# A change to a kernel

A Trainium2 kernel in Tile. Each change is traced through the code before it is run; then its result is given, and at the end why.

## The inputs

From the reference program:

~~~python
D_MODEL = 1024
BATCH = 1
SEQ = 256
DEPTH = 2
SSM_WIDTH = D_MODEL // 4
SSM_GROUP = 16
SSM_GROUPS = SSM_WIDTH // SSM_GROUP
SSM_STATE = 64
HEAD_DIM = 64
DSA_HEADS = (3 * D_MODEL // 8) // HEAD_DIM
DSA_WIDTH = DSA_HEADS * HEAD_DIM
DSA_LATENT = 2 * HEAD_DIM
IDX_HEADS = 4
IDX_DIM = 64
TOPK_MAX = 256
FOX_HEADS = (3 * D_MODEL // 8) // HEAD_DIM
FOX_WIDTH = FOX_HEADS * HEAD_DIM
REL_BUCKETS = 32
REL_MAX_EXACT = 16
REL_MAX_DIST = 128
FFN_HIDDEN = 2816
BLOCK_Q = 128
EPS = 1e-6
NEG = -1e30
IN_SPLITS = (SSM_WIDTH, DSA_WIDTH, DSA_LATENT, IDX_HEADS * IDX_DIM, IDX_DIM, IDX_HEADS,
             FOX_WIDTH, FOX_WIDTH, FOX_WIDTH, FOX_HEADS, D_MODEL, D_MODEL, D_MODEL)
IN_WIDTH = sum(IN_SPLITS)
kernel_name = 'hybrid_s5_dsa_fox_gated_block'
~~~

The reference program's inputs, by name, type and shape:

~~~text
x: float32 [1, 256, 1024]
ffn1_norm: float32 [2, 1024]
ffn1_w_gate: float32 [2, 1024, 2816]
ffn1_w_up: float32 [2, 1024, 2816]
ffn1_w_down: float32 [2, 2816, 1024]
mix_norm: float32 [2, 1024]
w_in: float32 [2, 1024, 5322]
ssm_lambda_re: float32 [2, 16, 64]
ssm_lambda_im: float32 [2, 16, 64]
ssm_log_dt: float32 [2, 16]
ssm_b_re: float32 [2, 16, 64, 16]
ssm_b_im: float32 [2, 16, 64, 16]
ssm_c_re: float32 [2, 16, 16, 64]
ssm_c_im: float32 [2, 16, 16, 64]
ssm_d: float32 [2, 256]
ssm_w_glu: float32 [2, 256, 512]
dsa_kv_norm: float32 [2, 128]
dsa_w_uk: float32 [2, 128, 64]
dsa_w_uv: float32 [2, 128, 64]
rel_bias: float32 [32, 6]
fox_b_f: float32 [2, 6]
w_branch_ssm: float32 [2, 256, 1024]
w_branch_dsa: float32 [2, 384, 1024]
w_branch_fox: float32 [2, 384, 1024]
w_out: float32 [2, 1024, 1024]
ffn2_norm: float32 [2, 1024]
ffn2_w_gate: float32 [2, 1024, 2816]
ffn2_w_up: float32 [2, 1024, 2816]
ffn2_w_down: float32 [2, 2816, 1024]
final_norm: float32 [1024]
~~~

## The kernel

This version passes the check below. Parts that the changes do not touch are left out, as marked.

~~~python
import math
from contextlib import ExitStack
import numpy as np
import concourse.bass as bass
import concourse.tile as tile
from concourse import mybir
F32 = mybir.dt.float32
F32R = mybir.dt.float32r
I32 = mybir.dt.int32
AF = mybir.ActivationFunctionType
OP = mybir.AluOpType
AX = mybir.AxisListType
PSUM = bass.MemoryType.PSUM
DRAM = bass.MemoryType.DRAM
P = 128
T = 256
D = 1024
KT = D // P
F = 2816
FK = F // P
L = 2
H = 6
HD = 64
TOPK = 64
NEG = -1e30
EPS = 1e-6
MAGIC = 12582912.0
U0, QB0, X0, QC0, V0, G0 = 0, 256, 640, 1092, 1860, 2250
CKV, QI, KI, WI, XW = 0, 128, 384, 448, 452
FC, VW = 384, 390
C_FFN1, C_MIX, C_FFN2, C_KV, C_D, C_LRE, C_LIM, C_DT, C_N = 0, 16, 32, 48, 50, 66, 82, 98, 114
SB, CH, NB = 4, 32, T // 4
ORDER = [("gate", "dsa", 0), ("gate", "dsa", 1), ("gate", "fox", 0), ("gate", "fox", 1), ("gate", "ssm", 0),
         ("branch", "dsa", 0), ("branch", "fox", 0), ("gate", "ssm", 1),
         ("glu", "ssm", 0), ("branch", "dsa", 1), ("branch", "ssm", 0), ("branch", "fox", 1), ("branch", "ssm", 1)]
GATE = {"ssm": 0, "dsa": 1, "fox": 2}
BRANCH_K = {"ssm": 2, "dsa": 3, "fox": 3}
WARM = 9
RAW_BUFS = 4
HI_AHEAD, LO_AHEAD = 4, 3
HI_FORCE, LO_FORCE = 2, 1
LATENCY, SAME = 0.2, 0.13
TICK, BACKLOG, PREP, EAGER = 1.5, 1.25, 0.0, -0.5
FEED, PACE = 0.3, 25.0
LAST = 8
T_BANKS = 4
def f_chunks():
    return [(c, min(512, F - c)) for c in range(0, F, 512)]
def plan(a):
    units = []
    def add(w, k0, nk, c0, n):
        k = k0
        while k < k0 + nk:
            m = min(2 if len(units) > 1 else 1, k0 + nk - k)
            units.append((w[k * P:(k + m) * P, c0:c0 + n].rearrange("(k p) c -> p k c", p=P), m, n))
            k += m
    def ffn(l, which):
        wg, wu, wd = (a[f"{which}_w_{n}"][l] for n in ("gate", "up", "down"))
        for i, (c0, n) in enumerate(f_chunks()):
            order = [(wg, 0), (wu, 0), (wg, 4), (wu, 4)] if i == 0 else [(wg, 0), (wg, 4), (wu, 0), (wu, 4)]
            for w, k0 in order:
                add(w, k0, 4, c0, n)
        for d in range(2):
            for k0 in range(0, FK, 4):
                add(wd, k0, min(4, FK - k0), d * 512, 512)
    def mix(l):
        w = a["w_in"][l]
        for k0 in (0, 4):
            add(w, k0, 4, X0, XW)
            add(w, k0, 4, U0, 256)
        for c0, n in ((V0, VW), (QC0, 512), (QC0 + 512, 256), (QB0, 384)):
            for k0 in (0, 4):
                add(w, k0, 4, c0, n)
        for kind, name, d in ORDER:
            if kind == "gate":
                for k0 in (0, 4):
                    add(w, k0, 4, G0 + GATE[name] * D + d * 512, 512)
            elif kind == "glu":
                add(a["ssm_w_glu"][l], 0, 2, 0, 512)
            else:
                add(a[f"w_branch_{name}"][l], 0, BRANCH_K[name], d * 512, 512)
        for k0 in (0, 4):
            for d in range(2):
                add(a["w_out"][l], k0, 4, d * 512, 512)
    for l in range(L):
        ffn(l, "ffn1")
        mix(l)
        ffn(l, "ffn2")
    return units
class Clock:
    def __init__(self):
        self.t = dict.fromkeys(("pe", "dve", "act", "pool", "dma"), 0.0)
        self.done = {}
        self.held = {"dve": [], "pool": []}
    def ready(self, ap, eng=None):
        t, by = self.done.get(ap.tensor.name, (0.0, eng))
        return t + (SAME if by == eng else LATENCY)
    def put(self, eng, cost, outs, ins, shared=False):
        start = max([self.t[eng]] + [self.ready(x, eng) for x in ins])
        if shared:
            for a, b in self.held["pool" if eng == "dve" else "dve"]:
                if a <= start < b:
                    start = b
            self.held[eng] = self.held[eng][-8:] + [(start, start + cost)]
        self.t[eng] = start + cost
        for x in outs:
            done = start + cost + (1.8 if eng == "dma" else 0)
            self.done[x.tensor.name] = max(self.done.get(x.tensor.name, (0.0, eng)), (done, eng))
    def after(self, eng, t):
        self.t[eng] = max(self.t[eng], t)
    def late(self, eng, cost, out, src):
        self.t[eng] += 1.0
        self.done[out.tensor.name] = max(self.t[eng], self.ready(src)) + cost + 3.0, "dma"
    @staticmethod
    def cost(eng, op, out, aps, kw):
        n = 1
        for d in out.shape[1:]:
            n *= d
        if eng == "pe":
            if op == "transpose":
                return 0.107
            if aps[1].dtype == F32:
                return (1 if aps[1].shape[0] > HD else 0.5) * (0.01 + max(n, out.shape[0]) / 600)
            return 0.0135 + max(n / 2400, out.shape[0] / 1200)
        scalars = sum(x.shape[1:] == (1,) or list(x.shape[1:]) == [1] for x in aps[2:])
        if eng == "act":
            return 0.2 + n / 1205 + 0.03 * scalars
        if eng == "pool":
            return 0.16 + n * (2.2e-3 if op == "tensor_tensor" else 3.4e-3 if scalars else 0.8e-3 if op == "memset" else 2e-3)
        if op == "tensor_tensor_reduce":
            scalars = 0
        if op in ("max", "match_replace"):
            n = max(x.shape[-1] for x in aps)
        if op == "tensor_tensor_scan":
            return 0.155 + n * 2e-3
        fast = op in ("tensor_scalar", "tensor_copy", "memset") and not any("ps_" in x.tensor.name for x in aps) and n > 128
        return 0.155 + n * (0.52e-3 if fast else 1.04e-3) + (0.06 * scalars if n > 16 else 0)
    @staticmethod
    def shared(eng, op, aps):
        if eng == "pool":
            return op != "memset"
        ins = [x for x in aps[1:] if "ps_" not in x.tensor.name and x.shape[1:] != (1,) and list(x.shape[1:]) != [1]]
        fast = op in ("tensor_scalar", "tensor_copy") and len(ins) == len(aps) - 1 and "ps_" not in aps[0].tensor.name
        return eng == "dve" and (fast or len(ins) > 1)
class Engine:
    def __init__(self, eng, name, clock):
        self.eng, self.name, self.clock = eng, name, clock
    def __getattr__(self, op):
        f = getattr(self.eng, op)
        def call(*args, **kw):
            aps = [x for x in list(args) + list(kw.values()) if isinstance(x, bass.AP)]
            if op == "dma_start":
# ... lines 153 to 155 left out
                if self.name == "sp":
                    self.clock.put("dma", n / 360e3, aps[:1], aps[1:])
                else:
                    self.clock.late(self.name, n / 360e3, aps[0], aps[1])
            elif aps:
                outs = aps[:1] + [x for k, x in kw.items() if k == "accum_out"]
                if op == "tensor_tensor_reduce":
                    outs.append(aps[-1])
                self.clock.put(self.name, Clock.cost(self.name, op, aps[0], aps, kw), outs, aps[1:],
                               Clock.shared(self.name, op, aps))
            return f(*args, **kw)
        return call
class Engines:
    def __init__(self, nc, clock):
        self.tensor = Engine(nc.tensor, "pe", clock)
        self.vector = Engine(nc.vector, "dve", clock)
        self.scalar = Engine(nc.scalar, "act", clock)
        self.gpsimd = Engine(nc.gpsimd, "pool", clock)
        self.sync = Engine(nc.sync, "sp", clock)
BANK = "bank"
class Trunk:
    def __init__(self, ctx, tc, a, out):
        self.clock = Clock()
        self.tc, self.nc, self.a, self.out = tc, Engines(tc.nc, self.clock), a, out
        self.ctx = ctx
        nc = self.nc
        pool = lambda **kw: ctx.enter_context(tc.tile_pool(**kw))
        self.const = pool(name="const", bufs=1, side="right")
        self.rawp = pool(name="raw", bufs=RAW_BUFS, side="right")
        self.small = pool(name="small", bufs=2, side="right")
        self.hpool = pool(name="h", bufs=1, side="left")
        self.piecep = pool(name="piece", bufs=1, side="left")
        self.accp = pool(name="acc", bufs=4, space=PSUM)
        self.tp = pool(name="tps", bufs=T_BANKS, space=PSUM)
        self.dram = pool(name="scratch", bufs=2, space=DRAM)
        self.tlive, self.tcount = {}, 0
        self.bg, self.wait, self.rank, self.due, self.backlog = [], {}, {}, {}, {}
        self.units = plan(a)
        self.raw, self.split_tiles, self.freed = {}, {}, {}
        self.n_dma = self.n_hi = self.n_lo = self.n_used = 0
    def bank_free(self, n=1):
        return all(self.tcount - T_BANKS + k not in self.tlive for k in range(n))
    def talloc(self):
        i = self.tcount
        assert self.bank_free(), "a scratch bank is still held"
        self.tcount += 1
        t = self.tp.tile([P, 512], F32, tag="t", name="ps_t")
        self.tlive[i] = t
        return i, t
    def bank(self):
        yield BANK
        return self.talloc()
    def banks(self):
        yield lambda: self.bank_free(2)
        return self.talloc(), self.talloc()
    def tfree(self, i):
        del self.tlive[i]
    def spawn(self, gen, rank=0, backlog=BACKLOG):
        self.rank[gen] = rank
        self.wait[gen] = None
        self.due[gen], self.backlog[gen] = math.inf, backlog
        self.bg.append(gen)
        return gen
    def urgency(self, g):
        return self.rank[g] if self.clock.t["pe"] < self.due[g] else 0
    def step(self, g):
        self.now = g
        try:
            self.wait[g] = next(g)
        except StopIteration:
            self.bg.remove(g)
    def blocked(self, g):
        w = self.wait[g]
        if w is BANK:
            return not self.bank_free()
        return not w() if callable(w) else w in self.bg
    def when(self, g):
        w = self.wait[g]
        return self.clock.ready(w) if isinstance(w, bass.AP) else 0.0
    def feed(self):
        now, ready = self.clock.t["pe"] + FEED, self.clock.ready
        while self.n_hi < min(self.n_used + HI_AHEAD, self.n_dma) and ready(self.raw[self.n_hi]) <= now:
            self.feed_hi(self.n_hi + 1)
        while self.n_lo < min(self.n_used + LO_AHEAD, self.n_hi) and ready(self.split_tiles[self.n_lo]) <= now:
            self.feed_lo(self.n_lo + 1)
    def tick(self):
        t = self.clock.t
        now = t["pe"]
        while t["pe"] < now + TICK:
            self.feed()
            for g in sorted(self.bg, key=self.urgency):
                if not self.blocked(g) and self.when(g) <= t["pe"] + EAGER and max(t["dve"], t["act"]) <= now + self.backlog[g]:
                    self.step(g)
                    break
            else:
                return
    def finish(self, *gens):
        while any(g in self.bg for g in gens):
            left = [g for g in gens if g in self.bg and not self.blocked(g)]
            left += [g for g in self.bg if g not in gens and not self.blocked(g)]
            assert left, "no generator can go on"
            self.step(min(left, key=lambda g: (g not in gens, self.when(g))))
    def feed_dma(self, upto):
        while self.n_dma < min(upto, len(self.units)):
            ap, nk, n = self.units[self.n_dma]
            t = self.rawp.tile([P, 2, 512], F32, tag="raw", name="raw")
            self.clock.after("dma", self.freed.get(self.n_dma - RAW_BUFS, 0.0))
            self.nc.sync.dma_start(t[:, :nk, :n], ap)
            self.raw[self.n_dma] = t
            self.n_dma += 1
    def feed_hi(self, upto):
        while self.n_hi < min(upto, len(self.units)):
            i = self.n_hi
            _, nk, n = self.units[i]
            self.feed_dma(i + 1)
            hi = self.piecep.tile([P, 2, 512], F32R, tag="hi", name="hi", bufs=HI_AHEAD + 1)
            self.nc.scalar.activation(hi[:, :nk, :n], self.raw[i][:, :nk, :n], AF.Copy)
            self.split_tiles[i] = hi
            self.n_hi += 1
    def feed_lo(self, upto):
        nc = self.nc
        while self.n_lo < min(upto, len(self.units)):
            i = self.n_lo
            _, nk, n = self.units[i]
            self.feed_hi(i + 1)
            src, hi = self.raw.pop(i)[:, :nk, :n], self.split_tiles[i]
            lo = self.piecep.tile([P, 2, 512], F32R, tag="lo", name="lo", bufs=LO_AHEAD + 1)
            nc.vector.tensor_tensor(lo[:, :nk, :n], src, hi[:, :nk, :n].bitcast(F32), op=OP.subtract)
            self.split_tiles[i] = (hi, lo)
            self.freed[i] = self.clock.ready(lo)
            self.n_lo += 1
            self.feed_dma(i + 1 + RAW_BUFS)
    def weights(self, nk, n):
        done = 0
        while done < nk:
            i = self.n_used
            _, m, w = self.units[i]
            assert w == n and done + m <= nk
            self.n_used += 1
            self.feed_lo(i + 1 + LO_FORCE)
            self.feed_hi(i + 1 + HI_FORCE)
            hi, lo = self.split_tiles.pop(i)
            for j in range(m):
                yield done + j, hi[:, j, :n], lo[:, j, :n]
                self.tick()
            done += m
    def acc(self, n=2):
        return [self.accp.tile([P, 512], F32, tag="acc", name="ps_acc") for _ in range(n)]
    def mm_tok(self, ps, xs, k0, nk, n, first, last):
        mm = self.nc.tensor.matmul
        for k, hi, lo in self.weights(nk, n):
            k += k0
            xh, xl = xs(k)
            for t in range(2):
                c = slice(t * P, t * P + P)
                mm(ps[t][:, :n], xh[:, c], hi, start=k == first, stop=False)
                mm(ps[t][:, :n], xh[:, c], lo, start=False, stop=False)
                mm(ps[t][:, :n], xl[:, c], hi, start=False, stop=k == last)
                if t == 0:
                    self.tick()
    def mm_col(self, ps, xs, k0, nk, n, first, last):
        mm = self.nc.tensor.matmul
        for k, hi, lo in self.weights(nk, n):
            k += k0
            xh, xl = xs(k)
            for i in range(n // P):
                c = slice(i * P, i * P + P)
                o = ps[i // 2][:, (i % 2) * T:(i % 2) * T + T]
                mm(o, hi[:, c], xh, start=k == first and i % 2 == 0, stop=False, skip_group_check=True)
                mm(o, hi[:, c], xl, start=False, stop=False, skip_group_check=True)
                mm(o, lo[:, c], xh, start=False, stop=k == last, skip_group_check=True)
                if i == 1:
                    self.tick()
    def hx(self, k):
        hi, lo = self.hT[k // 4]
        return hi[:, k % 4], lo[:, k % 4]
    def ts(self, o, i, s1, s2=None, op0=OP.mult, op1=None, eng=None):
        eng = eng or self.nc.vector
        if op1 is None:
            eng.tensor_scalar(o, i, s1, None, op0=op0)
        else:
            eng.tensor_scalar(o, i, s1, s2, op0=op0, op1=op1)
    def scale_rows(self, o, i, s):
        if self.clock.t["act"] < self.clock.t["dve"]:
            self.nc.scalar.activation(o, i, AF.Copy, scale=s)
        else:
            self.ts(o, i, s)
    def copy(self, o, i):
        if self.clock.t["act"] < self.clock.t["dve"]:
            self.nc.scalar.activation(o, i, AF.Copy)
        else:
            self.nc.vector.tensor_copy(o, i)
    def rsqrt(self, y, v):
        w = v.shape[1]
        m = self.small.tile([P, 2], F32, tag="rsqm", name="rsqm")[:, :w]
        t = self.small.tile([P, 2], F32, tag="rsqt", name="rsqt")[:, :w]
        self.ts(y.bitcast(I32), v.bitcast(I32), -0.5, 1597463007.0, OP.mult, OP.add)
        self.ts(m, v, -0.5)
        c = [slice(i, i + 1) for i in range(w)]
        for n in range(3):
            for i in c:
                self.ts(t[:, i], y[:, i], y[:, i], m[:, i], OP.mult, OP.mult)
            for i in c:
                self.ts(y[:, i], t[:, i], 1.5, y[:, i], OP.add, OP.mult)
    def poly(self, q, z, coefs, slow=False):
        self.ts(q, z, coefs[0])
        for i, c in enumerate(coefs[1:]):
            if slow or i % 3 == 2:
                yield q if slow else None
            self.nc.vector.scalar_tensor_tensor(q, q, float(c), z, op0=OP.add, op1=OP.mult)
# ... lines 366 to 404 left out
    def squares(self, src, ch, ss, ts=(0, 1)):
        for t in ts:
            j = self.small.tile([P, 512], F32, tag="junk", name="junk", bufs=1)
            self.nc.scalar.activation(j, src[:, t, ch * 512:ch * 512 + 512], AF.Square, accum_out=ss[:, t, ch:ch + 1])
        if ch == 0:
            self.ts(ss[:, :, 0], ss[:, :, 0], 1.0 / D, EPS, OP.mult, OP.add)
    def rstd_of(self, ss):
        v = self.small.tile([P, 2], F32, tag="var", name="var")
        r = self.small.tile([P, 2], F32, tag="rstd", name="rstd")
        self.nc.vector.scalar_tensor_tensor(v, ss[:, :, 1], 1.0 / D, ss[:, :, 0], op0=OP.mult, op1=OP.add)
        self.rsqrt(r, v)
        return r
    def norm_T(self, src, gcol, hT):
        nc = self.nc
        hi, lo = hT
# ... lines 420 to 441 left out
    def new_hT(self, ch):
        return tuple(self.hpool.tile([P, 4, T], F32R, tag=f"h{ch}{n}", name=f"h{ch}{n}") for n in "hl")
# ... lines 444 to 459 left out
    def last_chunk(self, ps, xs):
        nc, x, y = self.nc, self.x, self.y
        mm = nc.tensor.matmul
        tiles = list(self.weights(LAST, 512))
# ... lines 464 to 473 left out
        for t in range(2):
# ... lines 475 to 477 left out
            v = self.small.tile([P, 2], F32, tag="var", name="var")[:, :1]
            r = self.small.tile([P, 2], F32, tag="rstd", name="rstd")[:, :1]
# ... lines 480 to 485 left out
    def new_ss(self):
        self.ss = self.small.tile([P, 2, 2], F32, tag="ss", name="ss")
        self.nexthT = [None, None]
    def ffn(self, nxt):
# ... lines 490 to 493 left out
        with tc.tile_pool(name="ffn", bufs=1, side="left") as pool:
            ath = pool.tile([P, FK, T], F32R, name="ath")
            atl = pool.tile([P, FK, T], F32R, name="atl")
            rstd = None
            pend = None
            def up_T(act, k0, nk):
                yield act
                for b in range(0, nk, 2):
# ... lines 502 to 512 left out
            for ci, (c0, n) in enumerate(f_chunks()):
# ... lines 514 to 529 left out
                s = pool.tile([P, 2, 512], F32, tag="s", name="s")
                act = pool.tile([P, 2, 512], F32, tag="act", name="act", bufs=2)
# ... lines 532 to 539 left out
                for t in range(2):
                    nc.vector.scalar_tensor_tensor(act[:, t, :n], pu[t][:, :n], rstd[:, t:t + 1], s[:, t, :n],
                                                   op0=OP.mult, op1=OP.mult)
                if pend:
                    self.finish(pend)
                pend = self.spawn(up_T(act, c0 // P, n // P), -1)
            ax = lambda k: (ath[:, k], atl[:, k])
            gens = []
            for d in range(2):
                ps = self.acc()
                last = nxt is None and d == 1
                for k0 in range(0, FK - LAST if last else FK, 2):
                    if d == 0 and k0 + 2 > FK - 2:
                        self.finish(pend)
                    self.mm_tok(ps, ax, k0, 2, 512, 0, FK - 1)
# ... lines 555 to 559 left out
    def mix(self, l, nxt):
# ... lines 561 to 565 left out
        with tc.tile_pool(name="mix", bufs=1, side="left") as pool:
            self.mp = pool
            self.wuk = pool.tile([P, P], F32, name="wuk")
            self.wuv = pool.tile([P, HD], F32, name="wuv")
            self.bf = pool.tile([P, H], F32, name="bf")
# ... lines 571 to 581 left out
            rhalf = pool.tile([P, 2], F32, name="rhalf")
            self.ts(rhalf, rstd, 0.5)
            diag = pool.tile([P, 2, P], F32, tag="kd", name="diag")
# ... lines 585 to 589 left out
            rb = pool.tile([P, 2, 384], F32, tag="bm", name="rb")
            rb, rb8 = rb[:, 0, :T], rb[:, 1, :T]
            nc.vector.tensor_copy(rb, ps[:, :T])
            self.ts(rb8, rb, 0.125)
            self.tfree(i)
            xs = pool.tile([P, 2, XW], F32, tag="bl1", name="xs")
            for t in range(2):
                nc.scalar.activation(xs[:, t], px[t][:, :XW], AF.Copy, scale=rstd[:, t:t + 1])
            self.mm_col(pu, self.hx, 4, 4, 256, 0, 7)
            uT = pool.tile([P, 2, T], F32, tag="t1", name="uT")
            self.scaled(uT, [pu[0]], rb, 2)
            self.rows_read = self.qk_read = False
            gen_x = self.spawn(self.indexer(l, xs), 2)
            gen_s = self.spawn(self.ssm(l, uT), 4)
            vs = pool.tile([P, 2, VW], F32, name="vs")
            pv = self.acc()
            for k0 in (0, 4):
                self.mm_tok(pv, self.hx, k0, 4, VW, 0, 7)
            for t in range(2):
                nc.scalar.activation(vs[:, t], pv[t][:, :VW], AF.Copy, scale=rstd[:, t:t + 1])
            gen_g = self.spawn(self.forget(l, vs), 1)
            qcT = pool.tile([P, 3, T], F32, name="qcT")
            kcT = pool.tile([P, 3, T], F32, name="kcT")
            pq = self.acc()
            for k0 in (0, 4):
                self.mm_col(pq, self.hx, k0, 4, 512, 0, 7)
            pk = self.acc(1)
            self.scaled(qcT[:, 0:2], pq[:1], rb8, 2)
            nc.vector.tensor_tensor(qcT[:, 2], pq[1][:, :T], rb8, op=OP.mult)
            nc.vector.tensor_tensor(kcT[:, 0], pq[1][:, T:], rb, op=OP.mult)
            for k0 in (0, 4):
                self.mm_col(pk, self.hx, k0, 4, 256, 0, 7)
            self.scaled(kcT[:, 1:3], pk, rb, 2)
            gen_f = self.spawn(self.fox(gen_g, qcT, kcT, vs), 3)
            qbT = pool.tile([P, 3, T], F32, name="qbT")
            pq = self.acc()
            for k0 in (0, 4):
                self.mm_col(pq, self.hx, k0, 4, 384, 0, 7)
            self.scaled(qbT, pq, rb8, 3)
            self.qbT = qbT
            self.rows_read = True
            gate, merged, left = {}, [None, None], [3, 3]
            mgens = []
            self.new = [None, None]
            for kind, name, d in ORDER:
                if kind == "gate":
                    g = gate[name, d] = pool.tile([P, 2, 512], F32, tag="gate", name="gate", bufs=5)
                    pg = self.acc()
                    for k0 in (0, 4):
                        self.mm_tok(pg, self.hx, k0, 4, 512, 0, 7)
                    for t in range(2):
                        nc.scalar.activation(g[:, t], pg[t], AF.Tanh, scale=rhalf[:, t:t + 1])
                    continue
                if kind == "glu":
                    self.finish(gen_s)
                    self.ssm_T = self.glu()
                    continue
                if name != "ssm":
                    self.finish(*((gen_x,) if name == "dsa" else (gen_g, gen_f)))
                hi, lo = getattr(self, f"{name}_T")
                nk = BRANCH_K[name]
                pb = self.acc()
                self.mm_tok(pb, lambda k: (hi[:, k], lo[:, k]), 0, nk, 512, 0, nk - 1)
                g = gate[name, d]
                left[d] -= 1
                for t in range(2):
                    nc.vector.scalar_tensor_tensor(g[:, t], g[:, t], 1.0, pb[t], op0=OP.add, op1=OP.mult)
                    if merged[d] is not None:
                        m = merged[d][:, t]
                        nc.vector.tensor_tensor(m, m, g[:, t], op=OP.add)
                if merged[d] is None:
                    merged[d] = g
                if not left[d]:
                    self.new[d] = self.new_hT(d)
                    mgens.append(self.spawn(self.norm_T(merged[d], None, self.new[d]), -1))
            self.hT = self.new
            po = [self.acc(), self.acc()]
# ... lines 667 to 674 left out
    def scaled(self, o, ps, r, n):
        for i in range(0, n, 2):
            m = min(2, n - i)
            self.nc.vector.tensor_tensor(o[:, i:i + m], ps[i // 2][:, :m * T].rearrange("p (k t) -> p k t", t=T),
                                         r.unsqueeze(1).to_broadcast([P, m, T]), op=OP.mult)
    PARTS = ((slice(0, P), 0, P), (slice(P, 384), 1, T))
    def indexer(self, l, xs):
        nc, pool = self.nc, self.mp
        stt = nc.vector.scalar_tensor_tensor
        kd = pool.tile([P, 2, 2, HD], F32, tag="kd", name="kd")
        nc.vector.tensor_copy(kd, xs[:, :, KI:KI + HD].unsqueeze(2).to_broadcast([P, 2, 2, HD]))
        wi = pool.tile([P, 2, 4], F32, name="wi")
        self.ts(wi, xs[:, :, WI:WI + 4], 0.5)
        yield xs
        i, ps = yield from self.bank()
        for h in range(2):
            for t in range(2):
                nc.tensor.transpose(ps[:, h * T + t * P:h * T + t * P + P], xs[:, t, QI + h * P:QI + h * P + P], self.ident)
        yield ps
        qk = pool.tile([P, 3, T], F32, tag="bh2", name="qk")
# ... lines 695 to 705 left out
        score = pool.tile([P, 384], F32, tag="pt1", name="score", bufs=2)
        for p in range(2):
# ... lines 708 to 714 left out
            rel = pool.tile([P, 2, 384], F32, tag="st1", name="rel", bufs=2)
# ... lines 716 to 720 left out
                    b = self.ccm[:, T - n:] if h == 0 else score[:, c]
                    stt(score[:, c], rel[:, e, c], wi[:, t, h:h + 1], b, op0=OP.mult, op1=OP.add)
                if e == 0:
                    yield
        self.qk_read = True
        sc = pool.tile([P, 2], F32, name="sc")
        for t in range(2):
            j = self.small.tile([P, 512], F32, tag="junk", name="junk", bufs=1)
            nc.scalar.activation(j[:, :P], xs[:, t, CKV:CKV + P], AF.Square, accum_out=sc[:, t:t + 1])
        latent = self.spawn(self.latent(l, xs, sc), 1)
        for rd in range(TOPK // 8):
            for c, t, n in self.PARTS:
                m8 = pool.tile([P, 8], F32, tag="m8", name="m8", bufs=2)
                nc.vector.max(m8, score[:, c])
                nc.vector.match_replace(score[:, c], m8, score[:, c], -3e38)
                yield
        madd = pool.tile([P, 384], F32, name="madd")
        self.ts(madd, score, -2e38, NEG, OP.is_gt, OP.mult)
        def bias(p):
            bm = pool.tile([P, 2, 384], F32, tag="bm", name="bm")
            for c, t, n in self.PARTS:
                nc.gpsimd.tensor_tensor(bm[:, :, c], madd[:, c].unsqueeze(1).to_broadcast([P, 2, n]),
                                        self.biasT[:, 2 * p:2 * p + 2, T - n:], op=OP.add)
            return bm
        yield latent
        yield lambda: self.rows_read
        yield from self.attend(self.qbT, lambda p, r: self.kdT[r, :], bias, lambda h, t: self.vd[:, t], "1")
    def latent(self, l, xs, sc):
        nc, pool = self.nc, self.mp
        self.ts(sc, sc, 1.0 / P, EPS, OP.mult, OP.add)
        rc = pool.tile([P, 2], F32, name="rc")
        self.rsqrt(rc, sc)
        yield
        cn = pool.tile([P, 2, P], F32, tag="kd", name="cn")
        for t in range(2):
            self.ts(cn[:, t], xs[:, t, CKV:CKV + P], rc[:, t:t + 1])
        yield cn
        i, ps = yield from self.bank()
        for t in range(2):
            nc.tensor.transpose(ps[:, t * P:t * P + P], cn[:, t], self.ident)
        yield ps
        cT = pool.tile([P, T], F32, tag="kd", name="cT")
        nc.scalar.activation(cT, ps[:, :T], AF.Copy, scale=self.cols[:, C_KV + l:C_KV + l + 1])
        self.tfree(i)
        yield cT
        i, ps = yield from self.bank()
        nc.tensor.matmul(ps[:, :T], self.wuk, cT, start=True, stop=True)
        for t in range(2):
            nc.tensor.matmul(ps[:, T + t * HD:T + t * HD + HD], cT[:, t * P:t * P + P], self.wuv, start=True, stop=True)
        yield ps
        self.kdT = pool.tile([P, T], F32, name="kdT")
        nc.scalar.activation(self.kdT, ps[:, :T], AF.Copy)
        self.vd = pool.tile([P, 2, HD], F32, name="vd")
        nc.scalar.activation(self.vd, ps[:, T:T + P].rearrange("p (t d) -> p t d", t=2), AF.Copy)
        self.tfree(i)
    def attend(self, qT, keys, bias, vals, s):
        nc, pool = self.nc, self.mp
        hi = pool.tile([P, 3, T], F32R, tag=f"bh{s}", name="bh")
        lo = pool.tile([P, 3, T], F32R, tag=f"bl{s}", name="bl")
        setattr(self, "dsa_T" if s == "1" else "fox_T", (hi, lo))
        scored, used = [], [0]
        def scores():
            bm = bias(0)
            for p in range(H // 2):
                yield lambda: p < used[0] + 2
                got = yield from self.banks()
                for q, k in ((slice(P, T), slice(0, T)), (slice(0, P), slice(0, P))):
# ... lines 788 to 792 left out
                x = pool.tile([P, 2, 384], F32, tag=f"st{s}", name="st", bufs=2)
                mn, rs = (pool.tile([P, 2, 2], F32, tag=f"{n}{s}", name=n, bufs=2) for n in ("mn", "rs"))
                for e, (i, ps) in enumerate(got):
                    for c, t, n in self.PARTS:
                        nc.vector.tensor_tensor_reduce(x[:, e, c], ps[:, c], bm[:, e, c], -1.0, 3e38, OP.add, OP.min, mn[:, e, t:t + 1])
                    self.tfree(i)
                    for c, t, n in self.PARTS:
# ... lines 800 to 804 left out
                scored.append((x, rs))
        self.spawn(scores(), self.rank[self.now])
        for p in range(H // 2):
            yield lambda: len(scored) > p
            st, rs = scored[p]
            yield st
            ri = pool.tile([P, 2, 2], F32, tag=f"ri{s}", name="ri", bufs=2)
            nc.vector.reciprocal(ri, rs)
            pt = []
            for e in range(2):
# ... lines 815 to 822 left out
                x = pool.tile([P, 384], F32, tag=f"pt{s}", name="pt", bufs=2)
# ... lines 824 to 833 left out
            nc.scalar.activation(hi[:, p], ps[:, :T], AF.Copy)
            nc.vector.tensor_tensor(lo[:, p], ps[:, :T], hi[:, p].bitcast(F32), op=OP.subtract)
            self.tfree(i)
    def forget(self, l, vs):
        nc, pool = self.nc, self.mp
        tt, stt = nc.vector.tensor_tensor, nc.vector.scalar_tensor_tensor
        f, e, z, z2, q = (pool.tile([P, 2, H], F32, name=f"ft{i}") for i in range(5))
        yield vs
        tt(f, vs[:, :, FC:FC + H], self.bf.unsqueeze(1).to_broadcast([P, 2, H]), op=OP.add)
        yield f
        stt(z, f, -1.0, f, op0=OP.mult, op1=OP.min)
        yield z
        nc.scalar.activation(e, z, AF.Exp)
        yield e
        self.ts(z, e, 2.0, None, OP.add)
        yield z
        nc.vector.reciprocal(z, z)
        yield z
        tt(z, z, e, op=OP.mult)
        self.ts(f, f, 0.0, None, OP.min)
        yield z
        tt(z2, z, z, op=OP.mult)
        yield z2
        yield from self.poly(q, z2, [1 / 15, 1 / 13, 1 / 11, 1 / 9, 1 / 7, 1 / 5, 1 / 3], True)
        yield q
        stt(z, q, 1.0, z, op0=OP.add, op1=OP.mult)
        yield z
        stt(f, z, -2.0, f, op0=OP.mult, op1=OP.add)
        yield f
        i, ps = yield from self.bank()
        for t in range(2):
            nc.tensor.transpose(ps[:H, t * P:t * P + P], f[:, t], self.ident)
        yield ps
        cum = pool.tile([H, T], F32, name="cum")
        self.ts(cum, ps[:H, :T], -1.0)
        self.tfree(i)
        nc.vector.tensor_tensor_scan(cum, self.ones[:H, 0:1].to_broadcast([H, T]), cum, 0.0, op0=OP.mult, op1=OP.add)
        scr = self.dram.tile([H, T], F32, name="cumd")
        nc.gpsimd.dma_start(scr, cum)
        self.sums = self.spread(scr, 0)
        self.cumd = scr
        yield self.sums
    def spread(self, scr, p):
        n = self.mp.tile([P, 2, 384], F32, tag="fm", name="fm", bufs=2)
        self.nc.gpsimd.dma_start(n[:, :, P:], bass.AP(tensor=scr.tensor, offset=scr.offset + 2 * p * T, ap=[[0, P], [T, 2], [1, T]]))
        return n
    def fox(self, before, qcT, kcT, vs):
        nc, pool = self.nc, self.mp
        yield before
        yield lambda: self.qk_read
        yield kcT
        def bias(p):
            fm = self.sums
            if p + 1 < H // 2:
                self.sums = self.spread(self.cumd, p + 1)
            for o, i, n in ((slice(0, P), slice(P, 2 * P), P), (slice(P, 384), slice(P, 384), T)):
                nc.gpsimd.tensor_tensor(fm[:, :, o], fm[:, :, i], self.ccm[:, T - n:].unsqueeze(1).to_broadcast([P, 2, n]), op=OP.add)
            return fm
        yield from self.attend(qcT, lambda p, r: kcT[r, p, :], bias, lambda h, t: vs[:, t, h * HD:h * HD + HD], "2")
    def ssm(self, l, uT):
        nc, pool = self.nc, self.mp
        tt = nc.vector.tensor_tensor
        gen, begin = self.now, self.clock.t["pe"]
        quads = [(slice(m * CH, m * CH + CH), slice(i * CH, i * CH + CH), m, i) for m in range(4) for i in range(SB)]
        late = lambda n: self.due.__setitem__(gen, begin + n * PACE)
        late(0)
        yield uT
        u4 = pool.tile([P, 8, NB], F32, tag="u4", name="u4")
        for r, o, m, i in quads:
            self.copy(u4[o, m::4], uT[r].rearrange("p k (j i) -> p k i j", i=SB)[:, :, i])
            if i == SB - 1:
                yield
        late(1)
        w = pool.tile([P, 2, 8, NB], F32, tag="w", name="w")
        st = pool.tile([P, 2, 8, NB], F32, tag="st", name="state")
        half = [P, 2, 4, NB]
        yield u4
        for h in (0, 4):
            hs = slice(h, h + 4)
            cc = self.cs[:, hs].unsqueeze(1).to_broadcast(half)
            ss = self.sn[:, hs].unsqueeze(1).to_broadcast(half)
            i, ps = yield from self.bank()
# ... lines 916 to 922 left out
            t1 = pool.tile(half, F32, tag="t1", name="t1")
            t2 = pool.tile(half, F32, tag="t2", name="t2")
# ... lines 925 to 936 left out
            g1 = pool.tile(half, F32, tag="t1", name="g1")
            g2 = pool.tile(half, F32, tag="t2", name="g2")
            tt(g1, w[:, :, hs], cc, op=OP.mult)
            yield
            tt(g2, w[:, :, hs], ss, op=OP.mult)
            yield
            tt(st[:, 0, hs], g1[:, 0], g2[:, 1], op=OP.subtract)
            tt(st[:, 1, hs], g1[:, 1], g2[:, 0], op=OP.add)
            yield
            late(2)
        late(3)
        yield st
        i, y = yield from self.bank()
        y = y.rearrange("p (c t) -> p c t", c=8)
        for c in range(8):
            nc.tensor.matmul(y[:, c], self.kt[:, c], u4[:, c], start=c == 0, stop=False, skip_group_check=True)
            for j in range(2):
                nc.tensor.matmul(y[:, c, 1:], self.cx[:, j, c].rearrange("p k m -> p (k m)"), st[:, j, c, :NB - 1],
                                 start=False, stop=j == 1, skip_group_check=True)
            yield
        yield y
        q = pool.tile([P, 8, NB], F32, tag="t1", name="q")
        v = pool.tile([P, 8, NB], F32, tag="t2", name="v")
# ... lines 960 to 962 left out
        tt(q, q, y, op=OP.mult)
        nc.scalar.activation(q, q, AF.Tanh, scale=math.sqrt(2 / math.pi))
        yield q
        nc.vector.scalar_tensor_tensor(v, q, 1.0, y, op0=OP.add, op1=OP.mult)
        self.tfree(i)
        yield v
        vT = pool.tile([P, 2, T], F32, tag="u4", name="vT")
# ... lines 970 to 975 left out
    def halves(self, v, tag):
        both = self.mp.tile([P, 2, 2, T], F32R, tag=tag, name="ahl")
        hi, lo = both[:, 0], both[:, 1]
        self.nc.scalar.activation(hi, v, AF.Copy, scale=0.5)
        self.nc.vector.scalar_tensor_tensor(lo, v, 0.5, hi.bitcast(F32), op0=OP.mult, op1=OP.subtract)
        return hi, lo
    def glu(self):
        nc, pool = self.nc, self.mp
        pz = self.acc()
        self.mm_col(pz, lambda k: (self.geT[0][:, k], self.geT[1][:, k]), 0, 2, 512, 0, 1)
        th = pool.tile([P, 2, T], F32, tag="t2", name="th")
        v = pool.tile([P, 2, T], F32, tag="t1", name="av")
        nc.scalar.activation(th, pz[1].rearrange("p (k t) -> p k t", k=2), AF.Tanh, scale=0.5)
        nc.vector.scalar_tensor_tensor(v, th, 1.0, pz[0].rearrange("p (k t) -> p k t", k=2), op0=OP.add, op1=OP.mult)
        return self.halves(v, "st")
    def prep_once(self, pool, begun):
# ... lines 992 to 994 left out
        W = 16
        t3 = [pool.tile([P, W], F32, name=f"e{i}") for i in range(3)]
        dt = pool.tile([P, W], F32, name="dt")
        lr, li = self.cols[:, C_LRE:C_LRE + W], self.cols[:, C_LIM:C_LIM + W]
        yield from self.exp(dt, self.cols[:, C_DT:C_DT + W], t3)
        x = pool.tile([P, W], F32, name="lrdt")
        tt(x, lr, dt, op=OP.mult)
        self.mag = self.const.tile([P, W], F32, name="mag")
        yield from self.exp(self.mag, x, t3)
        ang = pool.tile([P, 8, W], F32, name="ang")
# ... lines 1005 to 1009 left out
        self.er = self.const.tile([P, 8, W], F32, name="er")
        self.ei = self.const.tile([P, 8, W], F32, name="ei")
        t4 = [pool.tile([P, 8, W], F32, name=f"sc{i}") for i in range(4)]
        yield from self.sincos(self.ei, self.er, ang, t4)
        m2 = pool.tile([P, W], F32, name="m2")
        self.mag4 = self.const.tile([P, W], F32, name="mag4")
        self.pw = self.const.tile([P, 2, 4, W], F32, name="pw")
        self.pwr = self.const.tile([P, 2, 4, W], F32, name="pwr")
# ... lines 1018 to 1023 left out
        nr, den, t = (pool.tile([P, W], F32, name=n) for n in ("nr", "den", "t16"))
# ... lines 1025 to 1039 left out
        self.sr = self.const.tile([P, W], F32, name="sr")
        self.si = self.const.tile([P, W], F32, name="si")
# ... lines 1042 to 1047 left out
    def loads(self, ss, early, begun):
        yield early
        for t in range(2):
            self.nc.sync.dma_start(self.x[:, t], self.a["x"][0, t * P:t * P + P])
        for ch in range(2):
            yield self.x
            self.squares(self.x, ch, ss)
        self.summed = True
        self.nc.sync.dma_start(self.ident, self.a["c_ident"])
        yield begun
        self.nc.sync.dma_start(self.ccm, self.a["c_causal"])
    def units_on(self, n):
        u = self.n_used + n
        yield lambda: self.n_used >= u
    def prep_bias(self, pool, begun):
        nc = self.nc
        yield begun
        oh = pool.tile([32, 384], F32, name="oh")
        rel = pool.tile([32, H], F32, name="relb")
        anti = pool.tile([P, P], F32, name="anti")
# ... lines 1068 to 1074 left out
        r = pool.tile([H, 384], F32, name="relrow")
        nc.vector.tensor_copy(r, ps[:H, :384])
        self.tfree(i)
        scr = self.dram.tile([H, 384], F32, name="reld")
        nc.gpsimd.dma_start(scr, r)
        toe = pool.tile([P, KT, T], F32, tag="xT", name="toe")[:, :H]
# ... lines 1081 to 1089 left out
    def prep_layer(self, l, pool, first=None):
# ... lines 1091 to 1094 left out
        b = pool.tile([P, 2, 8, 16], F32, name="bT")
        nc.sync.dma_start(b, a["l_b"][l])
        c = pool.tile([P, 2, 8, 16], F32, name="cT")
        nc.sync.dma_start(c, a["l_c"][l])
        cx = self.cx = self.const.tile([P, 2, 8, SB, CH], F32, tag="cx", name="cx")
        bp = pool.tile([P, KT, T], F32, tag="sq", name="bp").rearrange("p k t -> p (k t)")
        bp = bp.rearrange("p (j c k m) -> p j c k m", j=2, c=8, k=SB)
        m1, m2 = (pool.tile([P, SB, 8, 16], F32, name=f"pm{j}") for j in range(2))
        b0 = pool.tile([P, 2, 8, CH], F32, name="b0")
        kt = self.kt = self.const.tile([P, 8, P], F32, tag="kt", name="kt")
# ... lines 1105 to 1109 left out
        cc = pool.tile([P, 2, 8, 16], F32, name="cs_")
# ... lines 1111 to 1138 left out
        xt = self.xt = self.const.tile([P, 2, 8, P], F32, tag="xt", name="xt")
# ... lines 1140 to 1165 left out
        self.mg = self.const.tile([P, 8, NB], F32, tag="mg", name="mg")
        nc.gpsimd.tensor_copy(self.mg, self.mag4[:, ls].unsqueeze(2).to_broadcast([P, 8, NB]))
        nc.gpsimd.memset(self.mg[:, :, 0:1], 0.0)
        self.cs = self.const.tile([P, 8, NB], F32, tag="cs", name="cs")
        self.sn = self.const.tile([P, 8, NB], F32, tag="sn", name="sn")
        nc.gpsimd.memset(self.cs[:, :, 0:1], 1.0)
        nc.gpsimd.memset(self.sn[:, :, 0:1], 0.0)
        tmp = pool.tile([P, 8, NB // 2], F32, name="dbl")
# ... lines 1174 to 1186 left out
    def first_T(self, xT, k):
        hi, lo = (n[:, k % 4] for n in self.nexthT[k // 4])
        g = self.cols[:, C_FFN1 + k:C_FFN1 + k + 1]
        self.nc.scalar.activation(hi, xT[:, k], AF.Copy, scale=g)
        self.nc.vector.scalar_tensor_tensor(lo, xT[:, k], g, hi.bitcast(F32), op0=OP.mult, op1=OP.subtract)
    def warm_up(self):
        i, ps = self.talloc()
        for _ in range(WARM):
            self.nc.tensor.matmul(ps[:, :P], self.ones, self.ones, start=True, stop=True)
        self.tfree(i)
    def run(self):
        nc, tc, a = self.nc, self.tc, self.a
        cst = self.const
        self.cols = cst.tile([P, C_N], F32, name="cols")
        nc.sync.dma_start(self.cols, a["l_cols"])
        self.x = cst.tile([P, 2, D], F32, name="x")
        self.ident = cst.tile([P, P], F32, name="ident")
        self.ones = cst.tile([P, P], F32, name="ones")
        nc.vector.memset(self.ones, 1.0)
        warm = cst.tile([P, 1], F32, name="warm")
        nc.scalar.activation(warm, self.ones[:, 0:1], AF.Silu)
        self.ccm = cst.tile([P, T], F32, name="ccm")
        self.biasT = cst.tile([P, H, T], F32, name="biasT")
# ... lines 1210 to 1212 left out
        for l in range(L):
            with tc.tile_pool(name="prep", bufs=1, side="right") as pp:
                gens = []
                if l == 0:
                    xT = pp.tile([P, KT, T], F32, tag="xT", name="xT")
# ... lines 1218 to 1237 left out
    def late(self, name, shape):
        return self.ctx.enter_context(self.tc.tile_pool(name=name, bufs=1)).tile(shape, F32, name=name + "_t")
def trunk(tc, out, **a):
    with ExitStack() as ctx:
        t = Trunk(ctx, tc, a, out)
        ctx.enter_context(tc.manual_schedule())
        t.run()
def constants():
    p = np.arange(P)
    k = np.arange(T)
    d = np.maximum(255 - np.arange(384), 0)
    big = 16 + (np.log(np.maximum(d, 1).astype(np.float32) / np.float32(16)) / np.float32(math.log(8)) * np.float32(16)).astype(np.int32)
    bucket = np.where(d < 16, d, np.minimum(big, 31))
    return {
        "c_ident": np.eye(P, dtype=np.float32),
        "c_anti": np.ascontiguousarray(np.eye(P, dtype=np.float32)[::-1]),
        "c_causal": np.where(k[None, :] - P > p[:, None], np.float32(NEG), np.float32(0)),
        "c_buckets": (bucket[None, :] == np.arange(32)[:, None]).astype(np.float32),
    }
def layouts(inputs):
    g = {n: np.asarray(v) for n, v in inputs.items()}
    rows = [g[n].reshape(-1, P) for n in ("ffn1_norm", "mix_norm", "ffn2_norm", "dsa_kv_norm")]
    rows.append(np.tile(g["ssm_d"].reshape(-1, CH), (1, SB)))
# ... lines 1261 to 1272 left out
LAID_OUT = ("ffn1_norm", "mix_norm", "ffn2_norm", "dsa_kv_norm", "ssm_d", "ssm_lambda_re", "ssm_lambda_im", "ssm_log_dt",
            "ssm_b_re", "ssm_b_im", "ssm_c_re", "ssm_c_im")
def arguments(inputs):
    return {**{n: v for n, v in inputs.items() if n not in LAID_OUT}, **constants(), **layouts(inputs)}
def kernel(**inputs):
# ... lines 1278 to 1282 left out
    for name, v in arguments(inputs).items():
        v = np.ascontiguousarray(v)
        arrays[f"in_{name}_dram"] = v
        args[name] = nc.dram_tensor(f"in_{name}_dram", v.shape, mybir.dt.from_np(v.dtype), kind="ExternalInput").ap()
    out = nc.dram_tensor("out_0_dram", (1, T, D), F32, kind="ExternalOutput").ap()
# ... lines 1288 to 1292 left out
~~~

## The check

Each version is built for the chip and then run in the instruction-level simulator with its race detector on. The run must end, and the outputs must be finite and agree with the reference within bounds. A version can fail by a data race, a semaphore race, a deadlock, NaN or inf, wrong values, a read of memory that it has not written, or a refusal by the build. The simulator fills memory that was never written with NaN and refuses most reads of bytes that still belong to an earlier tile. Tile gives a tile its slot at its first write; tiles of one tag take their slots in the order in which the code first writes them, while other ready work may be reordered; a deadlock over slots is found when the kernel is built.

## Change 1, to the kernel above

~~~diff
--- before.py
+++ after.py
@@ -30,9 +30,9 @@
 FC, VW = 384, 390
 C_FFN1, C_MIX, C_FFN2, C_KV, C_D, C_LRE, C_LIM, C_DT, C_N = 0, 16, 32, 48, 50, 66, 82, 98, 114
 SB, CH, NB = 4, 32, T // 4
-ORDER = [("gate", "dsa", 0), ("gate", "dsa", 1), ("gate", "fox", 0), ("gate", "fox", 1), ("gate", "ssm", 0),
-         ("branch", "dsa", 0), ("branch", "fox", 0), ("gate", "ssm", 1),
-         ("glu", "ssm", 0), ("branch", "dsa", 1), ("branch", "ssm", 0), ("branch", "fox", 1), ("branch", "ssm", 1)]
+ORDER = [("gate", "ssm", 0), ("gate", "ssm", 1), ("gate", "dsa", 0), ("gate", "dsa", 1), ("glu", "ssm", 0), ("gate", "fox", 0),
+         ("branch", "ssm", 0), ("branch", "ssm", 1), ("branch", "dsa", 0), ("gate", "fox", 1),
+         ("branch", "fox", 0), ("branch", "dsa", 1), ("branch", "fox", 1)]
 GATE = {"ssm": 0, "dsa": 1, "fox": 2}
 BRANCH_K = {"ssm": 2, "dsa": 3, "fox": 3}
 WARM = 9
@@ -40,8 +40,8 @@
 HI_AHEAD, LO_AHEAD = 4, 3
 HI_FORCE, LO_FORCE = 2, 1
 LATENCY, SAME = 0.2, 0.13
-TICK, BACKLOG, PREP, EAGER = 1.5, 1.25, 0.0, -0.5
-FEED, PACE = 0.3, 25.0
+TICK, BACKLOG, PREP, EAGER = 1.5, 8.0, 0.0, -0.2
+FEED, FIRST, UNIT, LO_ROOM, HI_ROOM = 0.3, (3, 2), 2.7, 2.0, 3.5
 LAST = 8
 T_BANKS = 4
 def f_chunks():
@@ -189,7 +189,7 @@
         self.tp = pool(name="tps", bufs=T_BANKS, space=PSUM)
         self.dram = pool(name="scratch", bufs=2, space=DRAM)
         self.tlive, self.tcount = {}, 0
-        self.bg, self.wait, self.rank, self.due, self.backlog = [], {}, {}, {}, {}
+        self.bg, self.wait, self.rank, self.backlog = [], {}, {}, {}
         self.units = plan(a)
         self.raw, self.split_tiles, self.freed = {}, {}, {}
         self.n_dma = self.n_hi = self.n_lo = self.n_used = 0
@@ -213,11 +213,9 @@
     def spawn(self, gen, rank=0, backlog=BACKLOG):
         self.rank[gen] = rank
         self.wait[gen] = None
-        self.due[gen], self.backlog[gen] = math.inf, backlog
+        self.backlog[gen] = backlog
         self.bg.append(gen)
         return gen
-    def urgency(self, g):
-        return self.rank[g] if self.clock.t["pe"] < self.due[g] else 0
     def step(self, g):
         self.now = g
         try:
@@ -232,22 +230,30 @@
     def when(self, g):
         w = self.wait[g]
         return self.clock.ready(w) if isinstance(w, bass.AP) else 0.0
-    def feed(self):
+    def feed(self, hi=HI_AHEAD, lo=LO_AHEAD):
         now, ready = self.clock.t["pe"] + FEED, self.clock.ready
-        while self.n_hi < min(self.n_used + HI_AHEAD, self.n_dma) and ready(self.raw[self.n_hi]) <= now:
+        while self.n_hi < min(self.n_used + hi, self.n_dma) and ready(self.raw[self.n_hi]) <= now:
             self.feed_hi(self.n_hi + 1)
-        while self.n_lo < min(self.n_used + LO_AHEAD, self.n_hi) and ready(self.split_tiles[self.n_lo]) <= now:
+        while self.n_lo < min(self.n_used + lo, self.n_hi) and ready(self.split_tiles[self.n_lo]) <= now:
             self.feed_lo(self.n_lo + 1)
+    def spare(self, i):
+        return self.clock.t["pe"] + sum(UNIT * m * n / 1024 for _, m, n in self.units[self.n_used:i])
+    def room(self, backlog, now):
+        dve, act = self.clock.t["dve"], self.clock.t["act"]
+        if max(dve, act) > now + backlog:
+            return False
+        return self.n_lo == len(self.units) or dve < self.spare(self.n_lo) - LO_ROOM and act < self.spare(self.n_hi) - HI_ROOM
     def tick(self):
         t = self.clock.t
         now = t["pe"]
         while t["pe"] < now + TICK:
-            self.feed()
-            for g in sorted(self.bg, key=self.urgency):
-                if not self.blocked(g) and self.when(g) <= t["pe"] + EAGER and max(t["dve"], t["act"]) <= now + self.backlog[g]:
+            self.feed(*FIRST)
+            for g in sorted(self.bg, key=self.rank.get):
+                if not self.blocked(g) and self.when(g) <= t["pe"] + EAGER and self.room(self.backlog[g], now):
                     self.step(g)
                     break
             else:
+                self.feed()
                 return
     def finish(self, *gens):
         while any(g in self.bg for g in gens):
@@ -600,7 +606,7 @@
             self.scaled(uT, [pu[0]], rb, 2)
             self.rows_read = self.qk_read = False
             gen_x = self.spawn(self.indexer(l, xs), 2)
-            gen_s = self.spawn(self.ssm(l, uT), 4)
+            gen_s = self.spawn(self.ssm(l, uT), 3)
             vs = pool.tile([P, 2, VW], F32, name="vs")
             pv = self.acc()
             for k0 in (0, 4):
@@ -620,7 +626,7 @@
             for k0 in (0, 4):
                 self.mm_col(pk, self.hx, k0, 4, 256, 0, 7)
             self.scaled(kcT[:, 1:3], pk, rb, 2)
-            gen_f = self.spawn(self.fox(gen_g, qcT, kcT, vs), 3)
+            gen_f = self.spawn(self.fox(gen_g, qcT, kcT, vs), 4)
             qbT = pool.tile([P, 3, T], F32, name="qbT")
             pq = self.acc()
             for k0 in (0, 4):
@@ -727,7 +733,7 @@
         for t in range(2):
             j = self.small.tile([P, 512], F32, tag="junk", name="junk", bufs=1)
             nc.scalar.activation(j[:, :P], xs[:, t, CKV:CKV + P], AF.Square, accum_out=sc[:, t:t + 1])
-        latent = self.spawn(self.latent(l, xs, sc), 1)
+        latent = self.spawn(self.latent(l, xs, sc), 2)
         for rd in range(TOPK // 8):
             for c, t, n in self.PARTS:
                 m8 = pool.tile([P, 8], F32, tag="m8", name="m8", bufs=2)
@@ -893,17 +899,13 @@
     def ssm(self, l, uT):
         nc, pool = self.nc, self.mp
         tt = nc.vector.tensor_tensor
-        gen, begin = self.now, self.clock.t["pe"]
         quads = [(slice(m * CH, m * CH + CH), slice(i * CH, i * CH + CH), m, i) for m in range(4) for i in range(SB)]
-        late = lambda n: self.due.__setitem__(gen, begin + n * PACE)
-        late(0)
         yield uT
         u4 = pool.tile([P, 8, NB], F32, tag="u4", name="u4")
         for r, o, m, i in quads:
             self.copy(u4[o, m::4], uT[r].rearrange("p k (j i) -> p k i j", i=SB)[:, :, i])
             if i == SB - 1:
                 yield
-        late(1)
         w = pool.tile([P, 2, 8, NB], F32, tag="w", name="w")
         st = pool.tile([P, 2, 8, NB], F32, tag="st", name="state")
         half = [P, 2, 4, NB]
@@ -943,8 +945,6 @@
             tt(st[:, 0, hs], g1[:, 0], g2[:, 1], op=OP.subtract)
             tt(st[:, 1, hs], g1[:, 1], g2[:, 0], op=OP.add)
             yield
-            late(2)
-        late(3)
         yield st
         i, y = yield from self.bank()
         y = y.rearrange("p (c t) -> p c t", c=8)
~~~

### Trace

1. The diff, in order.
 - `ORDER` is permuted: 6 gates, 1 glu, 6 branches. Touches tags `gate`, `acc`, `h0h/h0l/h1h/h1l`, `t1`, `t2`, `st`, and the unit list.
 - `BACKLOG` 1.25 to 8.0, `EAGER` -0.5 to -0.2; `PACE` removed; `FIRST`, `UNIT`, `LO_ROOM`, `HI_ROOM` added.
 - `self.due` and `urgency` removed from `__init__` and `spawn`.
 - `feed` takes limits; `spare` and `room` are new; `tick` uses them. Touches tags `raw`, `hi`, `lo`.
 - Ranks: ssm 4 to 3, fox 3 to 4, latent 1 to 2.
 - In `ssm`, `gen`, `begin`, `late` and its calls are removed.
 No shape, access pattern, pool size or engine operand changes.

2. Weight order. `plan` walks `for kind, name, d in ORDER` and `mix` walks the same list. Gate consumes two groups of four k-tiles at n = 512; plan adds `add(w, k0, 4, ..., 512)` twice. Glu: plan adds 2 k-tiles, and `mm_col(..., 0, 2, 512, 0, 1)` takes 2. Branches take `BRANCH_K` on both sides: 2 for ssm, as one m = 2 unit; 3 for dsa, as m = 2 then m = 1. The assertion `w == n and done + m <= nk` holds throughout, and each unit's DRAM slice belongs to its user. Nothing is misaligned.

3. Is there a slot for the sixth gate tile? Tag `gate` has `bufs=5`. First writes by the Tanh activations: ssm0, ssm1, dsa0, dsa1, fox0. That is five live tiles. Branch ssm0: `merged[0]` is None and becomes ssm0's tile. Branch ssm1: `merged[1]` becomes ssm1's. Branch dsa0: `tensor_tensor(m, m, g[:, t], op=OP.add)` is the last access to dsa0's tile. Then gate fox1 is first written. Live are ssm0, ssm1, dsa1, fox0: four, so one slot is free.

4. Would strict rotation break that? A rotation would hand tile six the slot of tile one, ssm0, held as `merged[0]` until its norm, after branch fox0; that would be a cycle. In the earlier order, tile six was ssm1 and tile one was dsa0, held the same way as `merged[0]` with branch ssm0 still to come, while fox0 had just been released. That version builds, so slots come from a free pool, and dsa0's slot serves. The count closes on step 3.

5. Are the hidden activations overwritten while still read? `self.new[d] = self.new_hT(d)` uses tags `h{ch}{n}` with one buffer, while `self.hx` of the gates reads the old tile. `left[0]` goes 3, 2 (ssm0), 1 (dsa0), 0 (fox0). The spawn of `norm_T` for d = 0 therefore follows branch fox0. The last gate, fox1, stands directly before branch fox0, and its `mm_tok` calls are emitted by then. `left[1]` reaches 0 at branch fox1, the last entry. No reader of the old `hT` follows the first write of the new one. Whether a gate placed one entry later would have failed is not traced here; this one is placed safely.

6. Glu runs earlier. `self.finish(gen_s)` first exhausts `ssm`, so `geT` is set. `th` takes tag `t2`, `av` takes `t1`, `ahl` takes `st`. Their earlier holders `v`, `q` and `state` belong to `ssm`, whose emitted code is complete. Attention uses `st1`, `st2`, `pt1`, which are different tags. `ssm_T` is read first at branch ssm0, two entries after glu. Lines 970 to 975 of `ssm` are left out, but they are unchanged and precede the end of the generator.

7. Can `finish(gen_s)` find nothing to run? `ssm` waits only for `uT`, `u4`, `st`, `y` and scratch banks. `rows_read = True` is set before the `ORDER` loop, so the indexer is not stuck. A bank holder such as latent, forget or the indexer can be stepped through `left += ...`. A holder blocked on another generator while keeping a bank is not visible: `latent` calls `tfree(i)` before its next `bank()`, `forget` frees before its DMA, `ssm` frees y after `v`. `banks` takes both only once `bank_free(2)` holds.

8. Rank changes and shared tags. Does a slower fox or ssm, or a later latent, cross a tag? Tag `bh2` holds `qk`, then fox's `hi`; `yield lambda: self.qk_read` orders them. `bl1` holds `xs`, then dsa's `lo`; `yield latent` follows the last `xs` read. `bm` holds `rb`, then the bias; `yield lambda: self.rows_read` covers the last `rb8` read by `qbT`. `kd`: `cn` comes in latent, spawned after the indexer's score loop. `t1` holds `uT`, read for `u4` before `half` tiles of that tag. Each order is explicit and independent of rank. `finish(gen_x)` can step latent and scores, as they are in `self.bg`.

9. Feed bounds. With n_used = i + 1 while unit i is in use, `feed()` raises n_hi to at most i + 5: tiles i to i + 4, five, and `bufs=HI_AHEAD + 1` is 5. lo: i to i + 3, four of four. `FIRST` = (3, 2) is smaller, giving 4 and 3. The forced minimum stays `feed_lo(i + 2)`, `feed_hi(i + 3)`. Raw: `feed_dma(i + 1 + RAW_BUFS)` after lo i keeps units i + 1 to i + 4, four of four. The final `list(self.weights(LAST, 512))` holds 4 units, 4 hi and 4 lo, which fits.

10. `room` and `spare`. Units are triples `(ap, m, n)`, so `for _, m, n` unpacks. First trip: n_used = 1, n_lo small, sum of a few terms. Middle: a full unit adds 2.7 * 2 * 512 / 1024 = 2.7. End: `n_lo == len(self.units)` short-circuits. `room` only postpones background work; the `for ... else` still returns, and a step that leaves the PE clock still is bounded because engine clocks rise or generators finish.

11. Could a postponed prep generator trip `assert left`? `units_on` computes `u` at its first step; if that came inside a `finish`, `n_used` could not grow. The callers are in left-out lines of `prep_bias` and `prep_layer`, which `run` spawns. At the start DVE is little loaded and `dve < pe + spare - 2.0` normally holds, so an early step is likely. This remains a possibility without a line to show it.

12. Removed names. `urgency` was the only printed reader of `due`; all of `late(0)` to `late(3)` go with the definition, and `self.now` is still set for `attend`. `Engine` uses `clock.late`, a separate method, untouched. `sorted(self.bg, key=self.rank.get)` finds each generator, as `spawn` fills `rank`.

13. Values. Merging starts from ssm instead of dsa, with all three terms added once per half: only fp32 rounding moves. PSUM groups keep their start flags and tiles, so the bank and `has_written` use is as before.

14. Weighing. No fault follows from the printed lines. The riskiest new access is the first write of gate fox1 and of new `h0h`; they close on branch dsa0's last read and on gate fox1 standing before branch fox0. The remaining doubt is step 11, a build-time stop in unseen code. The forecast is a pass.

Verdict before the run: it passes the check (chance of passing: 87 in 100).

### Result

The version passed the check. It also gave the right result on a Trainium2 chip.

## Why change 1 passed

A near version deadlocked:

~~~text
DeadlockException: Deadlock detected!
Tile raw_3581 (needed by I-3582, InstDMACopy from kernel.py::173) is waiting for a slot of tag 'raw' (without tag= or offset=, a tile's tag is its name) of pool 'raw' (bufs=4); all of that tag's slots are held by raw_3458, raw_3498, raw_3519, raw_3542.
Tile gate_3436 (needed by I-3564, InstActivation from kernel.py::173) is waiting for a slot of tag 'gate' (without tag= or offset=, a tile's tag is its name) of pool 'mix' (bufs=5); all of that tag's slots are held by gate_2650, gate_2759, gate_2911, gate_3069, gate_3219.
If the tiles on a line above must be live at the same time, raise bufs= for their tag or give some of them another tag.
[cut]
~~~

From that version to this one (the hunks that bear on the fault; 12 others are left out):

~~~diff
--- before.py
+++ after.py
@@ -31,6 +31,7 @@
 C_FFN1, C_MIX, C_FFN2, C_KV, C_D, C_LRE, C_LIM, C_DT, C_N = 0, 16, 32, 48, 50, 66, 82, 98, 114
 SB, CH, NB = 4, 32, T // 4
-ORD = "gate.dsa.0 gate.dsa.1 gate.fox.0 gate.fox.1 gate.ssm.0 glu.ssm.0 branch.ssm.0 gate.ssm.1 branch.dsa.0 branch.fox.0 branch.ssm.1 branch.dsa.1 branch.fox.1"
-ORDER = [(k, n, int(d)) for k, n, d in (x.split(".") for x in ORD.split())]
+ORDER = [("gate", "ssm", 0), ("gate", "ssm", 1), ("gate", "dsa", 0), ("gate", "dsa", 1), ("glu", "ssm", 0), ("gate", "fox", 0),
+         ("branch", "ssm", 0), ("branch", "ssm", 1), ("branch", "dsa", 0), ("gate", "fox", 1),
+         ("branch", "fox", 0), ("branch", "dsa", 1), ("branch", "fox", 1)]
 GATE = {"ssm": 0, "dsa": 1, "fox": 2}
 BRANCH_K = {"ssm": 2, "dsa": 3, "fox": 3}
~~~

Tag `gate` has `bufs=5` and `ORDER` has six gates, so one gate tile must see its last access before the sixth is first written. A branch that finds `merged[d] is None` frees nothing, because `merged[d] = g` keeps its tile. Only a later branch of the same half, through `nc.vector.tensor_tensor(m, m, g[:, t], op=OP.add)`, ends its tile's use.

Here the first five are ssm0, ssm1, dsa0, dsa1, fox0. Branches ssm0 and ssm1 keep theirs, and `("branch", "dsa", 0)` ends dsa0's use just before `("gate", "fox", 1)`. Four remain held. The kernel before the change did the same with fox0 ahead of ssm1.

The near version wrote dsa0, dsa1, fox0, fox1, ssm0, then had only `branch.ssm.0` before `gate.ssm.1`. That branch made ssm0 `merged[0]`, so five were held. The message says this: `gate_3436` waits while five named gate tiles hold all slots. The message gives that tag `bufs=5`, as here, so the order makes the difference. The `raw_3581` line is likely the weight stream stalled behind that gate; the message does not link the two. That slots return only after the last access is Tile's rule; the message shows only that all five were held.

The trace in hindsight. Step 3 decided it, and step 5 rightly places the last gate before the first new `hT`.

Step 7 is false in "`ssm` waits only for `uT`, `u4`, `st`, `y` and scratch banks": the code also has `yield q` and `yield v`. An AP wait never makes `blocked` true, so the closure stands.

Step 10 is false in "`room` only postpones background work": with `BACKLOG` at 8.0 instead of 1.25 it also admits steps formerly refused.

Step 5's "would have failed" was not run. Step 6 took `geT` from left-out lines. Step 11 was a guess about `run`; the build settles that no assertion fires.

To carry over. When a list that allocates and releases tiles of one tag is reordered, count at each allocation beyond `bufs` which tiles have had their last access, and count a tile kept as an accumulator as still held.
